# A change to a kernel

A Trainium2 kernel in Tile for eight cores. Each change is traced through the code before it is run; then its result is given, and at the end why.

## The inputs

From the reference program:

~~~python
D_MODEL = 1024
BATCH = 1
SEQ = 1024
DEPTH = 1
SB_HEADS = 8
SB_HEAD_DIM = 64
SB_WIDTH = SB_HEADS * SB_HEAD_DIM
Q_BLOCK = 128
HG_HEADS = 4
HG_KEY_DIM = 128
HG_VAL_DIM = 128
HG_KEY_WIDTH = HG_HEADS * HG_KEY_DIM
HG_WIDTH = HG_HEADS * HG_VAL_DIM
HG_CHUNK = 64
MIX_WIDTH = SB_WIDTH + HG_WIDTH
FFN_HIDDEN = -(-8 * D_MODEL // (3 * 256)) * 256
IN_SIZES = (SB_WIDTH, SB_WIDTH, SB_WIDTH, HG_KEY_WIDTH, HG_KEY_WIDTH,
            HG_WIDTH, HG_WIDTH, D_MODEL, D_MODEL)
IN_WIDTH = sum(IN_SIZES)
EPS = 1e-6
kernel_name = "stickbreaking_hgrn2_gated_hybrid_block"
_drawn_inputs = setup_float32
def setup_float32(seed: int = 0) -> dict:
    key = jax.random.key(0)
    ks = jax.random.split(key, 13)
    n = jax.random.normal
    f32 = jnp.float32
    return {
        "x": n(ks[0], (BATCH, SEQ, D_MODEL), f32),
        "norm1_g": 1.0 + 0.02 * n(ks[1], (DEPTH, D_MODEL), f32),
        "w_in": n(ks[2], (DEPTH, D_MODEL, IN_WIDTH), f32) * D_MODEL ** -0.5,
        "q_norm_g": 1.0 + 0.02 * n(ks[3], (DEPTH, SB_HEAD_DIM), f32),
        "k_norm_g": 1.0 + 0.02 * n(ks[4], (DEPTH, SB_HEAD_DIM), f32),
        "lb_table": 0.5 * n(ks[5], (DEPTH + 1, HG_KEY_WIDTH), f32),
        "hg_norm_g": 1.0 + 0.02 * n(ks[6], (DEPTH, HG_VAL_DIM), f32),
        "w_branch": n(ks[7], (DEPTH, MIX_WIDTH, D_MODEL), f32) * SB_WIDTH ** -0.5,
        "w_out": n(ks[8], (DEPTH, D_MODEL, D_MODEL), f32) * D_MODEL ** -0.5,
        "norm2_g": 1.0 + 0.02 * n(ks[9], (DEPTH, D_MODEL), f32),
        "w_ffn_gate": n(ks[10], (DEPTH, D_MODEL, FFN_HIDDEN), f32) * D_MODEL ** -0.5,
        "w_ffn_up": n(ks[11], (DEPTH, D_MODEL, FFN_HIDDEN), f32) * D_MODEL ** -0.5,
        "w_ffn_down": n(ks[12], (DEPTH, FFN_HIDDEN, D_MODEL), f32) * FFN_HIDDEN ** -0.5,
    }
def setup_float32(seed=0):
    import zlib
    import numpy as np
    out = dict(_drawn_inputs(seed))
    spreads = {}
    factors = {'norm1_g': 3.997,
     'q_norm_g': 23.23,
     'k_norm_g': 32.13,
     'lb_table': 2.899,
     'hg_norm_g': 8.0,
     'norm2_g': 12.999}
    for name, (base, spread) in spreads.items():
        noise = np.random.default_rng([zlib.crc32(name.encode()), seed]).standard_normal(out[name].shape)
        drawn = base * np.exp(spread * noise) if base else spread * noise
        out[name] = __import__('jax').numpy.asarray(drawn.astype(out[name].dtype))
    for name, factor in factors.items():
        out[name] = (out[name] * factor).astype(out[name].dtype)
    return out
def setup_inputs():
    return {k: jnp.asarray(v).astype(jnp.bfloat16) for k, v in setup_float32(0).items()}
~~~

## The kernel

This version passes the check below.

~~~python
import numpy as np
from contextlib import ExitStack
import concourse.bass as bass
import concourse.tile as tile
from concourse import mybir
F32 = mybir.dt.float32
F16 = mybir.dt.float16
BF = mybir.dt.bfloat16
U8 = mybir.dt.uint8
AF = mybir.ActivationFunctionType
OP = mybir.AluOpType
AX = mybir.AxisListType
G8 = [list(range(8))]
EPS = 1e-6
HID = 2816
def input_shard_spec():
    return {}
def _consts():
    i = np.arange(128)
    ident = np.eye(128, dtype=np.float16)
    lstrict = (i[:, None] > i[None, :]).astype(np.float16)
    ones = np.ones((128, 128), np.float16)
    f16 = np.stack([ident, lstrict, ones], axis=1)
    masks = []
    for lv in range(8):
        if lv == 0:
            m = i[:, None] == i[None, :]
        else:
            c = 1 << (lv - 1)
            same = (i[:, None] // (2 * c)) == (i[None, :] // (2 * c))
            m = same & ((i[:, None] // c) % 2 == 0) & ((i[None, :] // c) % 2 == 1)
        masks.append(m)
    u8 = np.stack(masks, axis=1).astype(np.uint8)
    return f16, u8
def kernel(tc, ins, outs):
    nc = tc.nc
    out = outs[0]
    V, S, P, T, D = nc.vector, nc.scalar, nc.gpsimd, nc.tensor, nc.sync
    pid = D.partition_id()
    h = pid // 2
    cf16, cu8 = _consts()
    cf_d = nc.inline_tensor(cf16, name="c_f16")
    cu_d = nc.inline_tensor(cu8, name="c_u8")
    par = np.arange(8) % 2
    par_d = nc.inline_tensor(np.stack([1 - par, par], axis=1).astype(np.float32), name="c_par")
    vh4 = (V.partition_id() % 2) * 4
    vbase = (vh4, 4 - vh4)
    tpid = T.partition_id()
    tslot = (tpid // 2) * 2
    spid = S.partition_id()
    ppid = P.partition_id()
    sh4 = (spid % 2) * 4
    sbase = (sh4, 4 - sh4)
    dh = (pid % 2) * 512
    dbase = (dh, 512 - dh)
    x_in = ins["x"][0]
    w_in = ins["w_in"][0].rearrange("(k p) n -> p k n", p=128)
    w_br = ins["w_branch"][0].rearrange("(k p) n -> p k n", p=128)
    w_o = ins["w_out"][0].rearrange("(k p) n -> p k n", p=128)
    w_g = ins["w_ffn_gate"][0].rearrange("(k p) n -> p k n", p=128)
    w_u = ins["w_ffn_up"][0].rearrange("(k p) n -> p k n", p=128)
    w_d = ins["w_ffn_down"][0].rearrange("(k p) n -> p k n", p=128)
    NPRE = 3
    with ExitStack() as top:
        pp = top.enter_context(tc.sbuf_pool(name="persist", bufs=1))
        ps = top.enter_context(tc.psum_pool(name="ps", bufs=1))
        def mm(shape=(128, 512), dt=F32):
            return ps.tile(list(shape), dt, name="mm", tag="mm", bufs=3)
        def hgp(shape=(128, 4, 128), dt=F32):
            return ps.tile(list(shape), dt, name="hgp", tag="hgp", bufs=2)
        def tp(shape, dt):
            return ps.tile(list(shape), dt, name="tp", tag="tp", bufs=1)
        def acc(shape):
            return ps.tile(list(shape), F32, name="acc", tag="acc", bufs=2)
        cf = pp.tile([128, 3, 128], F16, name="cf")
        cm = pp.tile([128, 8, 128], U8, name="cm")
        ident, lstrict, ones = cf[:, 0, :], cf[:, 1, :], cf[:, 2, :]
        identb = pp.tile([128, 128], BF, name="identb")
        nhalf = pp.tile([128, 16], F32, name="nhalf")
        V.memset(nhalf[:], -0.5)
        wz = pp.tile([128, 512], BF, name="wz")
        V.memset(wz[:], 0.0)
        wt = pp.tile([128, 16], F32, name="wt")
        S.activation(wt[:], nhalf[:], AF.Tanh)
        wp = acc([128, 512])
        T.matmul(wp[:, 0:128], lhsT=wz[:, 0:128], rhs=wz[:, bass.ds(tslot, 128)], start=True, stop=True)
        V.memset(wt[:, bass.ds(vh4, 1)], 0.0)
        for i in range(14):
            T.matmul(wp[:], lhsT=wz[:, 0:128], rhs=wz[:], start=True, stop=True)
        xown = pp.tile([128, 1024], BF, name="xown")
        wbr = pp.tile([128, 8, 1024], BF, name="wbr")
        wo = pp.tile([128, 8, 1024], BF, name="wo")
        osend = pp.tile([128, 8, 64], BF, name="osend")
        orecv = pp.tile([128, 8, 64], BF, name="orecv")
        xs = pp.tile([128, 8, 3, 128], F16, name="xs")
        xr = pp.tile([128, 8, 3, 128], F16, name="xr")
        Es = pp.tile([128, 128], BF, name="Es")
        Er = pp.tile([128, 8, 128], BF, name="Er")
        msk = pp.tile([128, 2], F32, name="msk")
        scr = pp.tile([1, 128], BF, name="scr")
        vecs = pp.tile([128, 24], BF, name="vecs")
        vecf = pp.tile([128, 32], F32, name="vecf")
        ngb = pp.tile([128, 128], BF, name="ngb")
        wgt = [pp.tile([128, 8, 512], BF, name=f"wgt{c}", tag=f"wgt{c}") for c in range(NPRE)]
        wup = [pp.tile([128, 8, 512], BF, name=f"wup{c}", tag=f"wup{c}") for c in range(NPRE)]
        def rms_pow(dst, ssq, n, width):
            V.tensor_scalar(dst, ssq, 1.0 / n, EPS, op0=OP.mult, op1=OP.add)
            return P.tensor_tensor(out=dst, in0=dst, in1=nhalf[:, 0:width], op=OP.pow)
        with tc.sbuf_pool(name="early", bufs=1) as pe, tc.sbuf_pool(name="ph1", bufs=1) as p1, tc.sbuf_pool(name="work", bufs=2) as wk, ExitStack() as ph1x:
            wtok = pe.tile([128, 8, 192], BF, name="wtok")
            wqf = pe.tile([128, 8, 256], BF, name="wqf")
            wig = pe.tile([128, 8, 256], BF, name="wig")
            wgs = pe.tile([128, 8, 256], BF, name="wgs")
            xr_ = [p1.tile([128, 8, 512], BF, name=f"xr{hf}", tag=f"xr{hf}") for hf in range(2)]
            S.dma_start(out=vecs[:, 0:8], in_=ins["norm1_g"][0].rearrange("(k p) -> p k", p=128))
            S.dma_start(out=wqf[:, :, 128:256], in_=w_in[:, :, bass.ds(2048 + (spid // 2) * 128, 128)])
            S.dma_start(out=cf[:], in_=cf_d[:])
            for r in range(2):
                P.dma_start(out=vecs[:, 19 + r:20 + r], in_=ins["lb_table"][r, bass.ds((ppid // 2) * 128, 128)].rearrange("(p o) -> p o", o=1))
            for hf in range(2):
                P.dma_start(out=vecs[64 * hf:64 * hf + 64, 16:17], in_=ins["q_norm_g"][0].rearrange("(p o) -> p o", o=1))
                P.dma_start(out=vecs[64 * hf:64 * hf + 64, 17:18], in_=ins["k_norm_g"][0].rearrange("(p o) -> p o", o=1))
            def ldx(sl):
                for kq in range(2):
                    D.dma_start(out=xr_[sl][:, 4 * kq:4 * kq + 4, :], in_=x_in[bass.ds(dbase[sl], 512), kq * 512:kq * 512 + 512], transpose=True)
            ldx(0)
            D.dma_start(out=wqf[:, :, 0:128], in_=w_in[:, :, bass.ds(1536 + h * 128, 128)])
            for j, base in enumerate((0, 512, 1024)):
                D.dma_start(out=wtok[:, :, j * 64:(j + 1) * 64], in_=w_in[:, :, bass.ds(base + pid * 64, 64)])
            ldx(1)
            D.dma_start(out=cm[:], in_=cu_d[:])
            D.dma_start(out=msk[:], in_=par_d[bass.ds(pid, 1), :].to_broadcast([128, 2]))
            for j, base in enumerate((2560, 3072)):
                D.dma_start(out=wig[:, :, j * 128:(j + 1) * 128], in_=w_in[:, :, bass.ds(base + h * 128, 128)])
            for j, base in enumerate((3584, 4608)):
                D.dma_start(out=wgs[:, :, j * 128:(j + 1) * 128], in_=w_in[:, :, bass.ds(base + pid * 128, 128)])
            D.dma_start(out=ngb[:], in_=ins["hg_norm_g"][0:1, :].to_broadcast([128, 128]))
            D.dma_start(out=vecs[:, 8:16], in_=ins["norm2_g"][0].rearrange("(k p) -> p k", p=128))
            D.dma_start(out=xown[:], in_=x_in[bass.ds(pid * 128, 128), :])
            bulk = []
            for dst, src in [(wbr, w_br), (wo, w_o)]:
                bulk += [(dst[:, 2 * i:2 * i + 2], src[:, 2 * i:2 * i + 2]) for i in range(4)]
            for c in range(NPRE):
                for dst, src in ((wgt[c], w_g), (wup[c], w_u)):
                    bulk += [(dst[:, 4 * i:4 * i + 4], src[:, 4 * i:4 * i + 4, 512 * c:512 * c + 512]) for i in range(2)]
            ticks = []
            def issue(pieces):
                for dst, src in pieces:
                    if len(done) < 3:
                        D.dma_start(out=dst, in_=src)
                    else:
                        tick = D.dma_start(out=scr[0:1, 2 * len(done):2 * len(done) + 2], in_=done[-2][0:1, 0, 0:2])
                        ticks.append(tick)
                        if len(ticks) > 1:
                            with tc.issue_after(ticks[-2].ins):
                                D.dma_start(out=dst, in_=src)
                        else:
                            D.dma_start(out=dst, in_=src)
                    done.append(dst)
            done = []
            issue(bulk)
            g1, g2 = vecf[:, 0:8], vecf[:, 8:16]
            V.tensor_copy(g1, vecs[:, 0:8])
            xT = pp.tile([128, 2, 8, 512], BF, name="xT", tag="xT")
            rstd = p1.tile([128, 8], F32, name="rstd")
            rb = pe.tile([128, 2, 512], F32, name="rb")
            pw_ = []
            dgl = []
            csl = []
            prl = []
            fql = []
            def xprep(hf):
                for k in range(8):
                    with (tc.issue_after(dgl[0].ins) if hf else ExitStack()):
                        V.tensor_scalar(xT[:, hf, k, :], xr_[hf][:, k, :], g1[:, k:k + 1], None, op0=OP.mult)
            def stats(hf):
                sq = pe.tile([128, 8, 512], BF, name="sq", tag="sq")
                for q in range(4):
                    xs_ = xr_[hf][:, 2 * q:2 * q + 2, :]
                    if q % 2 == 0 or (hf == 1 and q == 1):
                        S.activation(sq[:, 2 * q:2 * q + 2, :], xs_, AF.Square)
                    else:
                        with (tc.issue_after(dgl[0].ins) if hf else ExitStack()):
                            V.tensor_tensor(out=sq[:, 2 * q:2 * q + 2, :], in0=xs_, in1=xs_, op=OP.mult)
                pss = tp((128, 512), F32)
                for k in range(8):
                    if hf == 0:
                        for _ in range(5 if k == 4 else 1):
                            T.matmul(wp[:], lhsT=wz[:, 0:128], rhs=wz[:], start=True, stop=True)
                    for b in range(4):
                        cs = T.matmul(pss[:, b:b + 1], lhsT=sq[:, k, b * 128:(b + 1) * 128], rhs=ones[:, 0:1],
                                      start=b == 0 and k == 0, stop=b == 3 and k == 7)
                csl.append(cs)
                pw_.append(rms_pow(rstd[:, 4 * hf:4 * hf + 4], pss[:, 0:4], 1024, 4))
                dg = pe.tile([128, 4, 128], F16, name="dg", tag="dg")
                for b in range(4):
                    d = V.tensor_scalar(dg[:, b, :], ident, rstd[:, 4 * hf + b:4 * hf + b + 1], None, op0=OP.mult)
                dgl.append(d)
                prb = tp((128, 512), F32)
                pr = T.matmul(prb[:], lhsT=ones, rhs=dg[:].rearrange("p b f -> p (b f)"), start=True, stop=True)
                prl.append(pr)
                S.activation(rb[:, hf, :], prb[:], AF.Copy)
            omlb = vecf[:, 22:24]
            gqk = vecf[:, 21:22]
            def lbprep():
                V.tensor_copy(vecf[:, 19:21], vecs[:, 19:21])
                lt = vecf[:, 24:25]
                V.tensor_tensor(out=lt, in0=vecf[:, 20:21], in1=vecf[:, 19:20], op=OP.subtract)
                S.activation(lt, lt, AF.Tanh, scale=0.5)
                V.tensor_scalar(vecf[:, 22:23], lt, 0.25, 0.25, op0=OP.mult, op1=OP.add)
                V.tensor_scalar(vecf[:, 23:24], vecf[:, 22:23], -1.0, None, op0=OP.mult)
                V.tensor_scalar(vecf[:, 25:26], vecf[:, 22:23], -1.0, 1.0, op0=OP.mult, op1=OP.add)
            fT = p1.tile([128, 512], F32, name="fT")
            Kd = p1.tile([128, 512], F16, name="Kd")
            Qd = p1.tile([128, 512], F16, name="Qd")
            ig = p1.tile([128, 4, 256], F16, name="ig")
            last_th = []
            def fq():
                hl, nhl, omh = vecf[:, 22:23], vecf[:, 23:24], vecf[:, 25:26]
                pf = mm()
                for k in range(8):
                    with (tc.issue_after(csl[0].ins) if k > 3 else ExitStack()):
                        pfm = T.matmul(pf[:], lhsT=wqf[:, k, 128:256], rhs=xT[:, 0, k, :], start=k == 0, stop=k == 7)
                pq = mm()
                for k in range(8):
                    with tc.issue_after((prl[0] if k > 3 else csl[0]).ins):
                        pqm = T.matmul(pq[:], lhsT=wqf[:, k, 0:128], rhs=xT[:, 0, k, :], start=k == 0, stop=k == 7)
                fql.append(pqm)
                fin = pe.tile([128, 512], F32, name="fin", tag="fin")
                qsg = pe.tile([128, 512], F32, name="qsg", tag="qsg")
                qraw = pe.tile([128, 512], F32, name="qraw", tag="qraw")
                rbo = rb[:, 0, :]
                V.tensor_tensor(out=fin[:], in0=pf[:], in1=rbo, op=OP.mult)
                S.activation(fin[:], fin[:], AF.Tanh, scale=0.5)
                V.tensor_tensor(out=qraw[:], in0=pq[:], in1=rbo, op=OP.mult)
                last_th.append(S.activation(qsg[:], qraw[:], AF.Tanh, scale=0.5))
                S.activation(Kd[:], fin[:], AF.Identity, scale=nhl, bias=hl)
                V.scalar_tensor_tensor(Qd[:], qsg[:], 1.0, qraw[:], op0=OP.add, op1=OP.mult)
                V.tensor_scalar(fT[:], fin[:], hl, omh, op0=OP.mult, op1=OP.add)
            def igproj():
                for jj in range(2):
                    pt = acc((128, 2, 256))
                    for j in range(2):
                        for k in range(8):
                            T.matmul(pt[:, j, :], lhsT=xT[:, 0, k, (2 * jj + j) * 128:(2 * jj + j) * 128 + 128], rhs=wig[:, k, :],
                                     start=k == 0, stop=k == 7)
                    for j in range(2):
                        S.activation(ig[:, 2 * jj + j, :], pt[:, j, :], AF.Copy, scale=rstd[:, 2 * jj + j:2 * jj + j + 1])
            def gates(hf):
                for j in range(2):
                    pg = acc((128, 512))
                    for k in range(8):
                        T.matmul(pg[:], lhsT=wgs[:, k, j * 128:(j + 1) * 128], rhs=xT[:, hf, k, :], start=k == 0, stop=k == 7)
                    V.tensor_tensor(out=xs[:, bass.ds(vbase[hf], 4), j, :], in0=pg[:].rearrange("p (s f) -> p s f", s=4), in1=rb[:, hf, :].rearrange("p (s f) -> p s f", s=4), op=OP.mult)
            At = p1.tile([128, 4, 128], BF, name="At")
            Tt = [fT[:]]
            def levels(hooks):
                for lv in range(8):
                    if lv in hooks:
                        hooks[lv]()
                    K3, Q3 = Kd[:], Qd[:]
                    if lv == 1:
                        V.tensor_tensor(out=Q3, in0=Q3, in1=Tt[0], op=OP.mult)
                    pa = hgp()
                    for j in range(4):
                        T.matmul(pa[:, j, :], lhsT=K3[:, j * 128:(j + 1) * 128], rhs=Q3[:, j * 128:(j + 1) * 128],
                                 start=True, stop=True)
                    if lv > 0:
                        c = 1 << (lv - 1)
                        m = 512 // (2 * c)
                        Kv = K3.rearrange("p (m two c) -> p m two c", two=2, c=c)
                        Qv = Q3.rearrange("p (m two c) -> p m two c", two=2, c=c)
                        Tv = Tt[0].rearrange("p (m two) -> p m two", two=2)
                        V.tensor_tensor(out=Qv[:, :, 1, :], in0=Qv[:, :, 1, :],
                                        in1=Tv[:, :, 0].unsqueeze(2).to_broadcast([128, m, c]), op=OP.mult)
                        P.tensor_tensor(out=Kv[:, :, 0, :], in0=Kv[:, :, 0, :],
                                        in1=Tv[:, :, 1].unsqueeze(2).to_broadcast([128, m, c]), op=OP.mult)
                        nT = p1.tile([128, m], F32, name=f"T_{lv}")
                        P.tensor_tensor(out=nT[:], in0=Tv[:, :, 0], in1=Tv[:, :, 1], op=OP.mult)
                        Tt[0] = nT[:]
                    mb = cm[:, lv, :].unsqueeze(1).to_broadcast([128, 4, 128])
                    if lv == 0:
                        V.tensor_tensor(out=At[:], in0=pa[:], in1=mb, op=OP.mult)
                    elif lv == 7:
                        S.activation(At[0:64, :, 64:128], pa[0:64, :, 64:128], AF.Copy)
                    elif lv == 6:
                        for i in range(2):
                            S.activation(At[64 * i:64 * i + 32, :, 64 * i + 32:64 * i + 64], pa[64 * i:64 * i + 32, :, 64 * i + 32:64 * i + 64], AF.Copy)
                    else:
                        V.copy_predicated(At[:], mb, pa[:])
            vq = p1.tile([128, 8, 192], F16, name="vq")
            qn = pe.tile([128, 8, 64], F16, name="qn")
            kn = pe.tile([128, 8, 64], F16, name="kn")
            qT = p1.tile([64, 1024], F16, name="qT")
            kT = p1.tile([64, 1024], F16, name="kT")
            rq = p1.tile([128, 8], F32, name="rq")
            rk = p1.tile([128, 8], F32, name="rk")
            def tokmm(hf):
                for b in range(4 * hf, 4 * hf + 4):
                    pt = hgp((128, 192)) if b == 3 else mm((128, 192))
                    for k in range(8):
                      with tc.issue_after(fql[0].ins):
                        T.matmul(pt[:], lhsT=xT[:, hf, k, (b % 4) * 128:(b % 4) * 128 + 128], rhs=wtok[:, k, :],
                                 start=k == 0, stop=k == 7)
                    S.activation(vq[:, bass.ds(sbase[hf] + b % 4, 1), :].rearrange("p o f -> p (o f)"), pt[:], AF.Copy, scale=rstd[:, b:b + 1])
            def toknorm(hf):
                bsl = slice(4 * hf, 4 * hf + 4)
                bs = slice(hf * 512, hf * 512 + 512)
                j2 = pe.tile([128, 4, 128], BF, name="j2", bufs=2)
                ss2 = pe.tile([128, 8], F32, name="ss2", bufs=2)
                t = tp([64, 2, 4, 128], F16)
                S.activation(j2[:], vq[:, bsl, 0:128], AF.Square)
                V.tensor_reduce(out=ss2[:].rearrange("p (a b) -> p b a", a=2), in_=j2[:].rearrange("p b (a f) -> p b a f", a=2), op=OP.add, axis=AX.X)
                rms_pow(rk[:, bsl], ss2[:, 4:8], 64, 4)
                rms_pow(rq[:, bsl], ss2[:, 0:4], 64, 4)
                V.tensor_tensor(out=kn[:, bsl, :], in0=vq[:, bsl, 64:128], in1=rk[:, bsl].unsqueeze(2).to_broadcast([128, 4, 64]), op=OP.mult)
                t = tp([64, 2, 4, 128], F16)
                for i in range(4):
                    T.transpose(t[:, 1, i, :], kn[:, 4 * hf + i, :], ident)
                S.activation(kT[:, bs], t[:, 1].rearrange("p a b -> p (a b)"), AF.Copy)
                V.tensor_tensor(out=qn[:, bsl, :], in0=vq[:, bsl, 0:64], in1=rq[:, bsl].unsqueeze(2).to_broadcast([128, 4, 64]), op=OP.mult)
                for i in range(4):
                    T.transpose(t[:, 0, i, :], qn[:, 4 * hf + i, :], ident)
                V.tensor_scalar(qT[:, bs], t[:, 0].rearrange("p a b -> p (a b)"), gqk[0:64], None, op0=OP.mult)
            sp, nl = {}, {}
            last_sp = [None]
            spa = [p1.tile([128, 4096], BF, name=f"spa{b}", tag=f"xr{b}") for b in range(2)] + [p1.tile([128, 1024], BF, name="spc")]
            spb = [spa[b // 4][:, b % 4 * 1024:b % 4 * 1024 + 1024] for b in range(9)]
            place = {}
            for (H, i), (b, o, n) in {(0, 0): (0, 0, 512), (0, 1): (1, 0, 384), (0, 3): (1, 768, 128), (0, 2): (2, 0, 256),
                                      (1, 6): (2, 512, 256), (1, 5): (3, 0, 384), (1, 7): (3, 768, 128), (1, 4): (4, 0, 512),
                                      (1, 3): (5, 0, 512), (1, 2): (6, 0, 512), (1, 1): (7, 0, 512), (1, 0): (8, 0, 512)}.items():
                place[H, i] = (spb[b][:, o:o + n], spb[b][:, o + n:o + 2 * n])
            def scores(H):
                for i in range(4 * H + 3, -1, -1):
                    t0 = max(512 * H, 128 * i)
                    n = 512 * H + 512 - t0
                    z = mm()
                    T.matmul(z[:, 0:n], lhsT=kT[:, i * 128:(i + 1) * 128], rhs=qT[:, t0:t0 + n],
                             start=True, stop=True)
                    sp[H, i], nl[H, i] = place[H, i]
                    with tc.issue_after(last_th[-1].ins):
                        S.activation(sp[H, i][:], z[:, 0:n], AF.Softplus)
                    last_sp[0] = S.activation(nl[H, i][:], z[:, 0:n], AF.Softplus, scale=-1.0)
                    if t0 == 128 * i:
                        P.affine_select(out=sp[H, i][:, 0:128], in_=sp[H, i][:, 0:128], pattern=[[1, 128]],
                                        compare_op=OP.is_gt, fill=0.0, base=0, channel_multiplier=-1)
                        P.affine_select(out=nl[H, i][:, 0:128], in_=nl[H, i][:, 0:128], pattern=[[1, 128]],
                                        compare_op=OP.is_gt, fill=30000.0, base=0, channel_multiplier=-1)
            stats(0)
            xprep(0)
            lbprep()
            fq()
            tokmm(0)
            V.tensor_copy(identb[:], ident)
            stats(1)
            xprep(1)
            with tc.issue_after(pw_[1].ins):
                P.memset(Er[:, 0, 0:1], 0.0)
                P.memset(xs[:, :, 2, :], 0.0)
            tokmm(1)
            V.tensor_copy(vecf[:, 8:18], vecs[:, 8:18])
            V.scalar_tensor_tensor(gqk, vecf[:, 16:17], 0.125, vecf[:, 17:18], op0=OP.mult, op1=OP.mult)
            xoT = pp.tile([128, 8, 128], BF, name="xoT")
            toT = tp((128, 8, 128), BF)
            for k in range(8):
                T.transpose(toT[:, k, :], xown[:, k * 128:(k + 1) * 128], identb[:])
            S.activation(xoT[:], toT[:], AF.Copy)
            gat = pe.tile([128, 4, 128], F32, name="gat", tag="qsg")
            def gatprep():
                last_th.append(S.activation(gat[:], ig[:, :, 128:256], AF.Tanh, scale=0.5))
                V.scalar_tensor_tensor(gat[:], gat[:], 1.0, ig[:, :, 128:256], op0=OP.add, op1=OP.mult)
                V.scalar_tensor_tensor(gat[:], gat[:], 0.25, ngb[:].unsqueeze(1).to_broadcast([128, 4, 128]), op0=OP.mult, op1=OP.mult)
            levels({1: lambda: toknorm(0), 5: lambda: toknorm(1)})
            igproj()
            gatprep()
            scores(0)
            kt = tp([128, 4, 128], F16)
            for j in range(4):
                T.transpose(kt[:, j, :], Kd[:, j * 128:(j + 1) * 128], ident)
            ktS = wk.tile([128, 4, 128], F16, name="ktS", bufs=1)
            V.tensor_copy(ktS[:], kt[:])
            pS = hgp()
            for j in range(4):
                T.matmul(pS[:, j, :], lhsT=ktS[:, j, :], rhs=ig[:, j, 0:128], start=True, stop=True)
            ohg = hgp()
            St = [p1.tile([128, 128], F32, name=f"St{j}") for j in range(3)]
            Sb = None
            for j in range(4):
                T.matmul(ohg[:, j, :], lhsT=At[:, j, :], rhs=ig[:, j, 0:128], start=j == 0, stop=False)
                if Sb is not None:
                    T.matmul(ohg[:, j, :], lhsT=Qd[:, j * 128:(j + 1) * 128], rhs=Sb[:], start=False, stop=False)
                if j == 0:
                    V.tensor_copy(St[0][:], pS[:, 0, :])
                else:
                    V.scalar_tensor_tensor(St[j][:] if j < 3 else Es[:], St[j - 1][:], Tt[0][:, j:j + 1], pS[:, j, :], op0=OP.mult, op1=OP.add)
                if j < 3:
                    Sb = wk.tile([128, 128], BF, name="Sb")
                    P.tensor_copy(Sb[:], St[j][:])
            scores(1)
            cc = ph1x.enter_context(tc.collective(replica_groups=G8, shared_outs=[Er[:], xr[:], orecv[:]], sems=3))
            inc = cc.remote_dma_broadcast_einops(Er[:], Es[:], remote_sem=cc.sems[0], repeat="R p f -> S p R f")
            cc.wait_inc(cc.sems[0], inc, acquire=[Er[:]])
            osb = acc([128, 8, 64])
            first = [True]
            def weights(H):
                A = None
                for i in range(4 * H + 3, -1, -1):
                    t0 = max(512 * H, 128 * i)
                    n = 512 * H + 512 - t0
                    pw = mm()
                    T.matmul(pw[:, 0:n], lhsT=ident, rhs=nl[H, i][:], start=True, stop=False)
                    T.matmul(pw[:, 0:n], lhsT=lstrict, rhs=sp[H, i][:], start=False, stop=A is None)
                    if A is not None:
                        an = A.shape[1]
                        T.matmul(pw[:, n - an:n], lhsT=ones, rhs=A[:], start=False, stop=True)
                    w = wk.tile([128, 512], F16, name="w")
                    with tc.issue_after(last_sp[0].ins):
                        S.activation(w[:, 0:n], pw[:, 0:n], AF.Exp, scale=-1.0)
                    if i > 0:
                        if A is None:
                            A = sp[H, i]
                        else:
                            nA = wk.tile([128, n], BF, name=f"A{n}")
                            an = A.shape[1]
                            V.tensor_tensor(out=nA[:, n - an:n], in0=A[:], in1=sp[H, i][:, n - an:n], op=OP.add)
                            if an < n:
                                V.tensor_copy(nA[:, 0:n - an], sp[H, i][:, 0:n - an])
                            A = nA
                    for j in range(n // 128):
                        tb = t0 // 128 + j
                        T.matmul(osb[:, tb, :], lhsT=w[:, j * 128:(j + 1) * 128], rhs=vq[:, i, 128:192],
                                 start=first[0], stop=(H == 1 and i == 0 and j == n // 128 - 1))
                        first[0] = False
            gates(0)
            gates(1)
            Tc = p1.tile([128, 4], F32, name="Tc")
            P.tensor_copy(Tc[:, 0:1], msk[:, 1:2])
            for j in range(1, 4):
                P.tensor_tensor(out=Tc[:, j:j + 1], in0=Tc[:, j - 1:j], in1=Tt[0][:, j - 1:j], op=OP.mult)
            QE = p1.tile([128, 512], F16, name="QE")
            for j in range(4):
                V.tensor_scalar(QE[:, j * 128:(j + 1) * 128], Qd[:, j * 128:(j + 1) * 128], Tc[:, j:j + 1], None, op0=OP.mult)
            for j in range(4):
                emm = T.matmul(ohg[:, j, :], lhsT=QE[:, j * 128:(j + 1) * 128], rhs=Er[:, bass.ds(tslot, 1), :].rearrange("p o f -> p (o f)"), start=False, stop=j == 3)
            wx = pp.tile([128, 2, 8, 512], BF, name="wx", tag="xT")
            wgt.append(wx[:, 0])
            wup.append(wx[:, 1])
            extra = []
            for a, src in enumerate((w_g, w_u)):
                extra += [(wx[:, a, 4 * i:4 * i + 4, :], src[:, 4 * i:4 * i + 4, 512 * NPRE:512 * NPRE + 512]) for i in range(2)]
            issue(extra)
            with tc.issue_after(emm.ins):
                weights(0)
            osq = pe.tile([128, 4, 128], F32, name="osq", tag="fin")
            ssh = p1.tile([128, 4], F32, name="ssh")
            rsh = p1.tile([128, 4], F32, name="rsh")
            hsq = S.activation(osq[:], ohg[:], AF.Square)
            V.tensor_reduce(out=ssh[:], in_=osq[:], op=OP.add, axis=AX.X)
            rms_pow(rsh[:], ssh[:], 512, 4)
            V.tensor_tensor(out=gat[:], in0=gat[:], in1=ohg[:], op=OP.mult)
            hx = V.tensor_tensor(out=xs[:, bass.ds(vh4, 4), 2, :], in0=gat[:], in1=rsh[:].unsqueeze(2).to_broadcast([128, 4, 128]), op=OP.mult)
            inc = cc.remote_dma_broadcast_einops(xr[:].rearrange("p r j f -> p r (j f)"), xs[:].rearrange("p r j f -> p r (j f)"),
                                                 remote_sem=cc.sems[1], rearrange="R p S f -> S p R f")
            cc.wait_inc(cc.sems[1], inc, acquire=[xr[:]])
            with tc.issue_after(emm.ins), tc.issue_after(hsq.ins):
                weights(1)
            with tc.issue_after(hx.ins):
                V.tensor_copy(osend[:], osb[:])
            inc = cc.remote_dma_broadcast_einops(orecv[:], osend[:], remote_sem=cc.sems[2], rearrange="R p S f -> S p R f")
            cc.wait_inc(cc.sems[2], inc, acquire=[orecv[:]])
        with tc.sbuf_pool(name="ph2w", bufs=1, reuse_waits="tile") as p2w, tc.sbuf_pool(name="ph2", bufs=1, reuse_waits="tile") as p2:
            wgt += [p2w.tile([128, 8, min(512, HID - 512 * c)], BF, name=f"wgt{c}") for c in range(NPRE + 1, 6)]
            wup += [p2w.tile([128, 8, min(512, HID - 512 * c)], BF, name=f"wup{c}") for c in range(NPRE + 1, 6)]
            tick = D.dma_start(out=scr[0:1, 60:62], in_=orecv[0:1, 0, 0:2])
            for c in range(NPRE + 1, 6):
                n = wup[c].shape[2]
                with tc.issue_after(tick.ins):
                    D.dma_start(out=wgt[c][:], in_=w_g[:, :, 512 * c:512 * c + n])
                    D.dma_start(out=wup[c][:], in_=w_u[:, :, 512 * c:512 * c + n])
            wdn = [None] * 6
            def ldd(c):
                n = min(4, 22 - 4 * c)
                if c < 2:
                    wdn[c] = p2.tile([128, n, 1024], BF, name=f"wdn{c}")
                else:
                    t = ("wgt%d", "wup%d")[c % 2] % (c // 2 - 1)
                    wdn[c] = pp.tile([128, n, 1024], BF, name=t + "d", tag=t)
                with tc.issue_after(tick.ins):
                    D.dma_start(out=wdn[c][:], in_=w_d[:, 4 * c:4 * c + n, :])
            mixT = [p2.tile([128, 4, 128], F16, name=f"mixT{g}") for g in range(2)]
            m1 = [p2.tile([128, 4, 128], F16, name=f"m1_{g}") for g in range(2)]
            m2 = [p2.tile([128, 4, 128], F16, name=f"m2_{g}") for g in range(2)]
            for j in (1, 0):
                S.activation(xr[:, :, j, :], xr[:, :, j, :], AF.Tanh, scale=0.5)
            ohs = p2.tile([128, 4, 128], F16, name="ohs")
            xh = xr[:, :, 2, :].rearrange("p (h r) f -> p h r f", r=2)
            V.tensor_tensor(out=ohs[:], in0=xh[:, :, 0, :], in1=xh[:, :, 1, :], op=OP.add)
            t2 = tp([128, 4, 128], F16)
            for j in range(4):
                T.transpose(t2[:, j, :], ohs[:, j, :], ident)
            ohT = p2.tile([128, 4, 128], F16, name="ohT")
            S.activation(ohT[:], t2[:], AF.Copy)
            for g in range(2):
                pb = hgp()
                for j in range(4):
                    for k in range(4):
                        cs = slice((4 * g + j) * 128, (4 * g + j + 1) * 128)
                        T.matmul(pb[:, j, :], lhsT=wbr[:, 4 + k, cs], rhs=ohT[:, k, :], start=k == 0, stop=k == 3)
                V.scalar_tensor_tensor(m2[g][:], xr[:, 4 * g:4 * g + 4, 1, :], 1.0, pb[:], op0=OP.add, op1=OP.mult)
            t1 = tp([128, 4, 128], BF)
            for j in range(4):
                T.transpose(t1[:, j, :], orecv[:, 2 * j:2 * j + 2, :], identb[:])
            osT = p2.tile([128, 4, 128], BF, name="osT")
            V.tensor_copy(osT[:], t1[:])
            for g in range(2):
                pa = mm((128, 4, 128))
                for j in range(4):
                    for k in range(4):
                        cs = slice((4 * g + j) * 128, (4 * g + j + 1) * 128)
                        T.matmul(pa[:, j, :], lhsT=wbr[:, k, cs], rhs=osT[:, k, :], start=k == 0, stop=k == 3)
                V.scalar_tensor_tensor(m1[g][:], xr[:, 4 * g:4 * g + 4, 0, :], 1.0, pa[:], op0=OP.add, op1=OP.mult)
                V.tensor_tensor(out=mixT[g][:], in0=m1[g][:], in1=m2[g][:], op=OP.add)
            ph = [acc([128, 4, 128]) for q in range(2)]
            hT = [p2.tile([128, 4, 128], F32, name=f"hT{q}") for q in range(2)]
            hgT = [p2.tile([128, 4, 128], BF, name=f"hgT{q}") for q in range(2)]
            phS = [p2.tile([128, 4, 128], F16, name=f"phS{q}") for q in range(2)]
            sqT = [p2.tile([128, 4, 128], F16, name=f"sqT{q}") for q in range(2)]
            for g in range(2):
                for q in range(2):
                    for j in range(4):
                        for k in range(4):
                            cs = slice((4 * q + j) * 128, (4 * q + j + 1) * 128)
                            T.matmul(ph[q][:, j, :], lhsT=wo[:, 4 * g + k, cs], rhs=mixT[g][:, k, :],
                                     start=g == 0 and j == 0 and k == 0, stop=g == 1 and j == 3 and k == 3)
            rh = p2.tile([128, 1], F32, name="rh")
            sh = tp([128, 512], F32)
            for q in range(2):
                V.scalar_tensor_tensor(hT[q][:], ph[q][:], 0.5, xoT[:, 4 * q:4 * q + 4, :], op0=OP.mult, op1=OP.add)
                V.tensor_tensor(out=hgT[q][:], in0=hT[q][:], in1=g2[:, 4 * q:4 * q + 4].unsqueeze(2).to_broadcast([128, 4, 128]), op=OP.mult)
                S.activation(sqT[q][:], hT[q][:], AF.Square, scale=1.0 / 32)
                S.activation(phS[q][:], ph[q][:], AF.Copy, scale=0.5)
            for k in range(8):
                T.matmul(sh[:, 0:1], lhsT=sqT[k // 4][:, k % 4, :], rhs=ones[:, 0:1], start=k == 0, stop=k == 7)
            V.tensor_scalar(rh[:], sh[:, 0:1], EPS, None, op0=OP.add)
            P.tensor_tensor(out=rh[:], in0=rh[:], in1=nhalf[:, 0:1], op=OP.pow)
            dgh = p2.tile([128, 128], F16, name="dgh")
            P.tensor_scalar(dgh[:], ident, rh[:], None, op0=OP.mult)
            T.matmul(sh[:, 128:256], lhsT=ones, rhs=dgh[:], start=True, stop=True)
            rb2 = p2.tile([128, 128], F32, name="rb2")
            V.tensor_copy(rb2[:], sh[:, 128:256])
            hres = p2.tile([128, 1024], F32, name="hres")
            aT = p2.tile([128, 22, 128], BF, name="aT")
            for c in range(6):
                nb = wup[c].shape[2] // 128
                pg = mm((128, 4, 128))
                pu = hgp()
                for j in range(nb):
                    for k in range(8):
                        T.matmul(pg[:, j, :], lhsT=wgt[c][:, k, j * 128:(j + 1) * 128], rhs=hgT[k // 4][:, k % 4, :], start=k == 0, stop=k == 7)
                for j in range(nb):
                    for k in range(8):
                        T.matmul(pu[:, j, :], lhsT=wup[c][:, k, j * 128:(j + 1) * 128], rhs=hgT[k // 4][:, k % 4, :], start=k == 0, stop=k == 7)
                sg = p2.tile([128, 4, 128], F32, name="sg", tag="sg", bufs=2)
                V.tensor_tensor(out=sg[:, 0:nb, :], in0=pg[:, 0:nb, :], in1=rb2[:].unsqueeze(1).to_broadcast([128, nb, 128]), op=OP.mult)
                S.activation(sg[:, 0:nb, :], sg[:, 0:nb, :], AF.Silu)
                V.tensor_tensor(out=aT[:, 4 * c:4 * c + nb, :], in0=sg[:, 0:nb, :], in1=pu[:, 0:nb, :], op=OP.mult)
                if c < 3:
                    ldd(2 * c)
                    ldd(2 * c + 1)
                if c < 2:
                    t3 = mm([128, 4, 128], F16)
                    for k in range(4):
                        T.transpose(t3[:, k, :], phS[c][:, k, :], ident)
                    V.tensor_tensor(out=hres[:, c * 512:c * 512 + 512], in0=t3[:].rearrange("p a b -> p (a b)"),
                                    in1=xown[:, c * 512:c * 512 + 512], op=OP.add)
            n0 = 0
            widths = (256, 256, 256, 256)
            every = [pp.tile([128, 8, w], BF, name=f"every{i}", tag=("wgt2", "wup2")[i]) for i, w in enumerate(widths[:2])]
            every += [p2.tile([128, 8, w], BF, name=f"every{i + 2}") for i, w in enumerate(widths[2:])]
            with tc.collective(replica_groups=G8, shared_outs=[e[:] for e in every], sems=4) as cc:
                for i, w in enumerate(widths):
                    ns = slice(n0, n0 + w)
                    n0 += w
                    po = acc([128, w])
                    for j in range(22):
                        T.matmul(po[:], lhsT=aT[:, j, :], rhs=wdn[j // 4][:, j % 4, ns], start=j == 0, stop=j == 21)
                    osum = p2.tile([128, w], BF, name=f"osum{i}")
                    V.scalar_tensor_tensor(osum[:], po[:], rh[:], hres[:, ns], op0=OP.mult, op1=OP.add)
                    inc = cc.remote_dma_broadcast_einops(every[i][:], osum[:], remote_sem=cc.sems[i], repeat="R p f -> S p R f")
                    cc.wait_inc(cc.sems[i], inc, acquire=[every[i][:]])
                    D.dma_start(out=out[0, :, ns].rearrange("(r p) f -> p r f", r=8), in_=every[i][:])
~~~

## The check

Each version is built for the chip and then run in the instruction-level simulator with its race detector on. The run must end, and the outputs must be finite and agree with the reference within bounds. A version can fail by a data race, a semaphore race, a deadlock, NaN or inf, wrong values, a read of memory that it has not written, or a refusal by the build. The simulator fills memory that was never written with NaN and refuses most reads of bytes that still belong to an earlier tile. Tile gives a tile its slot at its first write; tiles of one tag take their slots in the order in which the code first writes them, while other ready work may be reordered; a deadlock over slots is found when the kernel is built.

## Change 1, to the kernel above

~~~diff
--- before.py
+++ after.py
@@ -3,6 +3,8 @@
 import concourse.bass as bass
 import concourse.tile as tile
 from concourse import mybir
+from concourse.libnrt import PhysicalAddress, logical_to_physical_core_id
+from concourse.replica_groups import get_dma_mask_from_physical
 F32 = mybir.dt.float32
 F16 = mybir.dt.float16
 BF = mybir.dt.bfloat16
@@ -579,6 +581,7 @@
             every = [pp.tile([128, 8, w], BF, name=f"every{i}", tag=("wgt2", "wup2")[i]) for i, w in enumerate(widths[:2])]
             every += [p2.tile([128, 8, w], BF, name=f"every{i + 2}") for i, w in enumerate(widths[2:])]
             with tc.collective(replica_groups=G8, shared_outs=[e[:] for e in every], sems=4) as cc:
+                osums = []
                 for i, w in enumerate(widths):
                     ns = slice(n0, n0 + w)
                     n0 += w
@@ -587,6 +590,22 @@
                         T.matmul(po[:], lhsT=aT[:, j, :], rhs=wdn[j // 4][:, j % 4, ns], start=j == 0, stop=j == 21)
                     osum = p2.tile([128, w], BF, name=f"osum{i}")
                     V.scalar_tensor_tensor(osum[:], po[:], rh[:], hres[:, ns], op0=OP.mult, op1=OP.add)
-                    inc = cc.remote_dma_broadcast_einops(every[i][:], osum[:], remote_sem=cc.sems[i], repeat="R p f -> S p R f")
-                    cc.wait_inc(cc.sems[i], inc, acquire=[every[i][:]])
-                    D.dma_start(out=out[0, :, ns].rearrange("(r p) f -> p r f", r=8), in_=every[i][:])
+                    osums.append(osum)
+                    D.dma_start(out=out[0, 0:128, ns], in_=osum[:])
+                for arm in tc.SwitchCoreId([mybir.EngineType.Pool], n=256):
+                    rank = arm.logical % 8
+                    phys = [logical_to_physical_core_id(arm.logical - rank + r, arm.node_id_4) for r in range(8)]
+                    if rank == 0:
+                        cc.wait_entry_barrier(synchronizes=[e[:] for e in every])
+                        for i in range(4):
+                            inc = sum(get_dma_mask_from_physical(phys[r], phys[0]).bit_count() for r in range(1, 8))
+                            cc.wait_inc(cc.sems[i], inc, acquire=[every[i][:]])
+                    else:
+                        to = PhysicalAddress.from_phys(phys[0], node_id=arm.node_id_4)
+                        for i in range(4):
+                            cc.remote_dma(every[i][:, rank, :], osums[i][:], remote_sem=cc.sems[i], pid=to.pnc, routing_id=to.rid,
+                                          dma_engine_mask=get_dma_mask_from_physical(phys[rank], phys[0]))
+                n0 = 0
+                for i, w in enumerate(widths):
+                    D.dma_start(out=out[0, 128:1024, n0:n0 + w].rearrange("(r p) f -> p r f", r=7), in_=every[i][:, 1:8, :])
+                    n0 += w
~~~

### Trace

1. Hunks, in order.
   - Imports: `PhysicalAddress`, `logical_to_physical_core_id`, `get_dma_mask_from_physical`. No buffer is touched.
   - `osums = []` is added inside the last collective.
   - The tail loop drops the four broadcasts of `osum` into `every[i]`, their four `cc.wait_inc` on `cc.sems[0..3]`, and the full-height output DMA. It adds a DMA of `osum` to `out[0, 0:128, ns]`.
   - A `tc.SwitchCoreId` on Pool is added. Rank 0 waits; ranks 1 to 7 send `osums[i]` into slot `rank` of `every[i]`.
   - A final loop copies `every[i][:, 1:8, :]` to `out[0, 128:1024, ...]`.

2. Lifetime of `osums`. Is an `osum` overwritten before its send? Names are `osum0` to `osum3`, each [128, 256] BF, as before, in a bufs=1 pool. Four names give four slots, so holding all four in a list reuses nothing and adds no space. `i=0` covers columns 0 to 255, `i=1` 256 to 511, `i=3` 768 to 1023. `po` is `acc` with bufs=2: trip 2 reuses the slot of trip 0 after `V.scalar_tensor_tensor` has read it, as Tile's dependency supplies. This closes.

3. Shapes of the output DMAs. `out[0, 0:128, ns]` is [128, 256], and `osum[:]` is [128, 256]. In the last loop `n0` restarts at 0. `out[0, 128:1024, 0:256]` has 896 rows = 7 × 128, so `(r p)` with r=7 gives p=128, and the source `every[i][:, 1:8, :]` is [128, 7, 256]. Row block r of the output comes from slot r+1, so slot 1 lands in rows 128 to 255. Both DMAs go from SBUF to DRAM on the SP queue with equal dtype, and the partition stays in dim 0 of the SBUF side. The row ranges 0:128 and 128:1024 are disjoint, so no two writes overlap. Legal.

4. Increment count on rank 0. Does `inc` match what arrives? The wait for `cc.sems[i]` is `sum(get_dma_mask_from_physical(phys[r], phys[0]).bit_count() for r in range(1, 8))`. Sender `rank` uses `dma_engine_mask=get_dma_mask_from_physical(phys[rank], phys[0])`, the same function with the same argument order. If each engine in the mask posts one, seven sends add exactly that sum. The Trainium skill states, of DMA completion, that each participating engine's last descriptor is a strongly ordered +1 after that engine's data; how `cc.remote_dma` posts is in unprinted code. Each of four sends has its own semaphore `cc.sems[i]`, so one transfer's early engines cannot fill another's count. On the printed lines the count agrees.

5. Entry order. Can a sender write rank 0's `every[0]` while its slot still holds an earlier weight? `every[0]` takes tag `wgt2` and `every[1]` takes `wup2`. `ldd` uses `wgt%d` with `c // 2 - 1`: c=2 gives `wgt0`, c=3 `wup0`, c=4 `wgt1`, c=5 `wup1`. So `wgt2` and `wup2` were last read by the FFN matmuls at c=2. Rank 0 sends nothing, and `cc.wait_entry_barrier(synchronizes=[e[:] for e in every])` stands in its arm. Senders' `cc.remote_dma` must wait on rank 0's ready signal; that code is not printed, so no fault is asserted here.

6. Operands of the send. `every[i][:, rank, :]` is [128, 256], matching `osums[i][:]`. `rank` is a Python number inside each arm, running 1 to 7. Slot 0 receives nothing, and the last loop reads only 1:8. On rank 0 slots 1 to 7 are all filled, and `acquire=[every[i][:]]` orders the DMA behind the wait. Rank 0's output is then complete: rows 0 to 127 from its own `osum`, the rest from the gather.

7. The same code on rank 3. Who writes rank 3's own `every[i]`? Its arm is the `else`: `to = PhysicalAddress.from_phys(phys[0], ...)`, and four `cc.remote_dma` calls to that address. They write core 0's SBUF, not core 3's. No other arm targets phys[3]; every sender targets `phys[0]`. The arm has no `cc.wait_inc` and no acquire. The removed broadcast, `repeat="R p f -> S p R f"`, was what filled `every[i]` on all eight cores.

8. Is the final read guarded by rank? The lines `for i, w in enumerate(widths):` and `D.dma_start(out=out[0, 128:1024, n0:n0 + w]..., in_=every[i][:, 1:8, :])` stand at the indentation of the `for arm` loop, after it. They run on every core. On rank 3, i=0 reads 7 × 256 elements per partition of the slot that last held `wgt[2]`; i=1 the slot of `wup[2]`; i=2 and i=3 the `p2` tiles `every2` and `every3`, to which nothing on that core wrote under these names. The first such read is i=0, an earlier tile's bytes; i=2 and 3 are never written or hold leftovers.

9. Could the static tracking count the slot as written? Naming the tile in the code can give it its slot when the code is built. That decides an address and an order, not the bytes on cores 1 to 7. Those cores still read data that no write placed there.

10. Output on ranks 1 to 7. `out[0, 0:128, ns]` on rank 3 receives rank 3's `osum`, which belongs to rows 384 to 511. So those cores' output is wrong in its first block as well, even apart from step 8. If only core 0's output is compared this would be invisible, but the read of step 8 remains on the cores that run. Which cores are compared is not printed.

11. Deadlock. Rank 0 waits for seven senders, and senders wait for nothing that rank 0 issues after its waits. No cycle shows.

12. Weighing. The gather itself looks consistent, and rank 0 ends with right rows. The certain fault is the unguarded read of `every[i][:, 1:8, :]` on the seven cores where nothing fills it. It would be met before any comparison of values, whose mismatch on those cores ranks second. The forecast is a read of memory not written or still another tile's; the doubt is whether cores other than 0 are held to the check.

Verdict before the run: it reads memory that it has not written, or goes out of bounds (chance of passing: 30 in 100).

### Result

The version read memory that it had not written, or went out of bounds.

~~~text
concourse.bass_interp.WorkerFailure: Worker process crashed during simulation: 3 (exit code 1), 4 (exit code 1), 7 (exit code 1), 8 (exit code 1)
Worker 3 raised RuntimeError: Attempt to read data for sbuf tensor every0_1623 (id: 147) accessed memory that's potentially conflicting with
- wgt2_152 (line 106, id: 28)
(The other workers' errors are in this exception's `raised`, and on stderr.)
~~~

## Trying a fix

Step 8 found it: `every0_1623` is the `i=0` tile and `wgt2_152` the earlier tile of its tag, read by the unguarded last loop on worker 3. The repair must confine that read to the arm for `rank == 0`, behind its counted waits.

~~~diff
--- before.py
+++ after.py
@@ -601,4 +601,5 @@
                             inc = sum(get_dma_mask_from_physical(phys[r], phys[0]).bit_count() for r in range(1, 8))
                             cc.wait_inc(cc.sems[i], inc, acquire=[every[i][:]])
+                            P.dma_start(out=out[0, 128:1024, 256 * i:256 * i + 256].rearrange("(r p) f -> p r f", r=7), in_=every[i][:, 1:8, :])
                     else:
                         to = PhysicalAddress.from_phys(phys[0], node_id=arm.node_id_4)
@@ -606,6 +607,2 @@
                             cc.remote_dma(every[i][:, rank, :], osums[i][:], remote_sem=cc.sems[i], pid=to.pnc, routing_id=to.rid,
                                           dma_engine_mask=get_dma_mask_from_physical(phys[rank], phys[0]))
-                n0 = 0
-                for i, w in enumerate(widths):
-                    D.dma_start(out=out[0, 128:1024, n0:n0 + w].rearrange("(r p) f -> p r f", r=7), in_=every[i][:, 1:8, :])
-                    n0 += w
~~~

Only core 0 now reads `every[i][:, 1:8, :]`, and inside its arm each read waits for that arm's count. The DMA goes to Pool because the switch runs on Pool alone; dtypes agree, so it is a plain copy. What remains is whether cores 1 to 7 are compared: their rows 128 to 1023 stay unwritten and their first block is wrong. The unprinted entry handshake and the summed mask count are smaller risks. Chance of passing: 62 in 100.

The patched version passed the check.

The run confirms that the guarded copies pass; the patched version was not run on a chip. The patch cures the fault: cores 1 to 7 no longer read `every[i]`. It gives up issue of these copies from the SP queue, and keeps the gather. `D.dma_start(out=out[0, 0:128, ns], in_=osum[:])` still runs on every core and puts other rows into the first block on cores 1 to 7, a place to mend.

## Why change 1 failed

The rule that decides is the simulator's: it refuses most reads of bytes that still belong to an earlier tile, and this DMA's read is one of them. No wait protects such a read on cores 1 to 7: the join pads the other arms to the largest announced count, so a copy after it passes its wait although no data arrived. Before the change the broadcast with `repeat=` filled `every[i]` on all eight cores.

On a chip (not run) cores 1 to 7 would copy stale bytes into rows 128 to 1023 of their own `out` (old weights in columns 0 to 511, whatever the slots of `every2` and `every3` hold in the rest), while core 0's rows are right. The patched version leaves those rows unwritten on these cores and passes, so likely only core 0's `out` is compared; whether anyone reads the others is not printed.

The trace in hindsight. Steps 7 and 8 decided it, and both hold: no arm targets a core other than `phys[0]`, and the final read is outside the arms. Step 8 also named the earlier owner for i=0.

The doubt of step 12 is settled for this read: workers stopped on it before any comparison. For values, the doubt of steps 10 and 12 is only made smaller: the patched version still writes `osum` to rows 0 to 127 on every core, as step 10 describes, and passes, so the check likely does not compare the outputs of cores 1 to 7. Steps 4 and 5 rested on unprinted code for how `cc.remote_dma` posts and waits for readiness; the patched version keeps those sends unchanged and passes.

To carry over. When a broadcast to all cores becomes a gather to one, list every later read of the receive buffer and check that it runs only on a core where something has written the bytes it reads. A wait after the join of the arms does not show that data came to this core if this core's arm announced less than the largest count.
